# A change to a kernel

A Trainium2 kernel in raw Bass. Each change is traced through the code before it is run; then its result is given, and at the end why.

## The inputs

From the reference program:

~~~python
D_MODEL = 1024
BATCH = 1
SEQ = 256
DEPTH = 1
RWKV_WIDTH = D_MODEL // 2
RWKV_HEAD = 64
RWKV_HEADS = RWKV_WIDTH // RWKV_HEAD
DECAY_RANK = 64
AAA_RANK = 64
GATE_RANK = 128
RWKV_SPLITS = (RWKV_WIDTH, 2 * RWKV_WIDTH, 3 * RWKV_WIDTH,
               3 * RWKV_WIDTH + DECAY_RANK, 3 * RWKV_WIDTH + DECAY_RANK + AAA_RANK)
N_RWKV_COLS = 3 * RWKV_WIDTH + DECAY_RANK + AAA_RANK + GATE_RANK
LNX_EPS = 64e-5
S5_WIDTH = D_MODEL // 2
S5_GROUP = 16
S5_GROUPS = S5_WIDTH // S5_GROUP
S5_STATE = 64
STEP_MIN = 1e-3
STEP_MAX = 1e-1
N_IN_COLS = N_RWKV_COLS + S5_WIDTH + 2 * D_MODEL
D_FF = 256 * ((8 * D_MODEL // 3 + 255) // 256)
CONV_WIDTH = 3
NORM_EPS = 1e-6
DEPTH_2 = 2
CTX_LEN = 256
GRID_W = 64
GLA_HEADS = 4
GLA_KEY = D_MODEL // 2
GLA_VAL = D_MODEL
GLA_DK = GLA_KEY // GLA_HEADS
GLA_DV = GLA_VAL // GLA_HEADS
GLA_GATE_RANK = 16
GLA_TAU = 16.0
GLA_CHUNK = 64
MLA_HEADS = D_MODEL // 128
MLA_Q_RANK = 3 * D_MODEL // 8
MLA_KV_RANK = D_MODEL // 4
MLA_NOPE = 128
def setup_inputs(seed=0):
    out = dict(first_inputs(seed))
    for name, value in second_inputs(seed + 1).items():
        if name != "x":
            out[name + "_2"] = value
    return out
def setup_inputs(seed=0):
    import zlib
    import numpy as np
    out = dict(_drawn_inputs(seed))
    spreads = {}
    factors = {'b_gate': 8.0,
     'rwkv_w2': 8.0,
     'rwkv_lnx_b': 4.528,
     's5_a_re': 8.0,
     's5_b_glu': 8.0,
     'ffn_conv_b': 3.477,
     'ctx_2': 8.0,
     'c_ctx_2': 8.0,
     'b_ada_2': 6.305,
     'b_in_2': 8.0,
     'gla_wa_f_2': 8.0,
     'gla_ba_f_2': 44.443,
     'gla_wa_b_2': 8.0,
     'gla_ba_b_2': 33.67,
     'gla_norm_g_2': 8.0,
     'mla_q_norm_2': 8.0,
     'mla_kv_norm_2': 8.0,
     'mla_wuq_2': 8.0,
     'mla_wukv_2': 6.327,
     'mla_wo_2': 6.447,
     'conv_dw_2': 2.856,
     'conv_db_2': 8.0,
     'conv_ln_g_2': 35.404,
     'conv_ln_b_2': 64.0,
     'ffn_db_2': 8.0}
    for name, (base, spread) in spreads.items():
        noise = np.random.default_rng([zlib.crc32(name.encode()), seed]).standard_normal(out[name].shape)
        drawn = base * np.exp(spread * noise) if base else spread * noise
        out[name] = __import__('jax').numpy.asarray(drawn.astype(out[name].dtype))
    for name, factor in factors.items():
        out[name] = (out[name] * factor).astype(out[name].dtype)
    return out
~~~

## The kernel

This version passes the check below. Parts that the changes do not touch are left out, as marked.

~~~python
from contextlib import ExitStack
import numpy as np
import concourse.bass as bass
from concourse import mybir
P = 128
F32 = mybir.dt.float32
U32 = mybir.dt.uint32
ALU = mybir.AluOpType
ACT = mybir.ActivationFunctionType
AX_X = mybir.AxisListType.X
D = 1024
DT = D // P
TX = 256
EPS = 1e-6
RW = 512
RH = 64
RT = RW // P
# ... lines 18 to 23 stand in the diff
FF1 = 2816
FT = FF1 // P
LAYERS = 2
GH, GDK, GDV = 4, 128, 256
LEVELS = 7
MH = 8
MLA_SCALE = (128 + 64) ** -0.5
ALPHA = (2.0 * LAYERS) ** 0.25
CW = 31
CPAD = (CW - 1) // 2
IN0 = dict(q=0, k=512, v=1024, r=2048, f=3072, b=3088, cq=3104, ckv=3488, kr=3744, ca=3808, cg=4832, gate=5856)
# ... lines 35 to 40 left out
SLAB = 8
# ... lines 42 to 60 left out
def shape_tables():
# ... lines 62 to 92 left out
    part = np.zeros((P, P))
    part[[64 * e + s for e in range(2) for s in swapped(64)], np.arange(P)] = 1
    return one, np.concatenate(mats + masks + [rope, twice.astype(np.float32), part.astype(np.float32)], 1)
ONE_NAMES = ["ident", "blk64", "low16 up16", "lowoff id64", "up64 upd64", "strips"]
# ... lines 97 to 142 left out
class Steps:
    def __init__(self, sem, table):
        self.sem, self.table, self.n = sem, table, 0
    def step(self, name=None):
        self.n += 1
        if name is not None:
            self.table[name] = (self.sem, self.n)
        return 1
def build(nc, t_in, out, known):
    table, stream, slab_last, job_of = {}, [], {}, {}
    ctx = ExitStack()
    with ctx:
        total = 53200
        sb = ctx.enter_context(nc.sbuf_tensor("sb", [P, total], F32))
        ps = ctx.enter_context(nc.psum_tensor("ps", [P, BANKS, 512], F32))
        sem = lambda n: ctx.enter_context(nc.semaphore(n))
        vector_steps, scalar_steps, pool_steps = sem("vector_steps"), sem("scalar_steps"), sem("pool_steps")
# ... lines 160 to 166 left out
        def alloc(*shape):
            n = int(np.prod(shape))
            a = sb[:, top[0]:top[0] + n]
            top[0] += n
            assert top[0] <= total, top[0]
            if len(shape) == 2:
                a = a.rearrange("p (a b) -> p a b", b=shape[1])
            elif len(shape) == 3:
                a = a.rearrange("p (a b c) -> p a b c", b=shape[1], c=shape[2])
            return a
# ... lines 177 to 179 left out
        C = {n: one[:, i, :] for i, n in enumerate(ONE_NAMES)}
        C["ones"] = alloc(P)
        for n in ONE_NAMES[2:5]:
            C[n.split()[0]], C[n.split()[1]] = C[n][:, 0:64], C[n][:, 64:128]
# ... lines 184 to 189 stand in the diff
            c = PCOL[(key, i)] if (key, i) in PCOL else PCOL[key + (i,)]
            return par[:, c:c + n]
        pe = act = ve = po = None
        names = dict(loaded, V=vector_steps, A=scalar_steps, G=pool_steps, T=tensor_jobs)
        T, A, V, G = (Steps(x, table) for x in "TAVG")
        def step_of(step):
            if not known:
                return tensor_jobs, 1
            return names[known[step][0]], known[step][1]
        def at(step):
            return step_of(step)[1]
        block = ctx.enter_context(nc.Block())
        xT = X[:, :, 0:TX]
# ... lines 203 to 271 left out
        H = alloc(DT, 512)
# ... lines 273 to 289 left out
        S = alloc(2, GH, GDV)
# ... lines 291 to 326 left out
        acc = lambda m: conv_slot[m][:, 0:512]
        top[0] = b2_mark + FT * 512 + 8 * (TX + 2) + 4 * 512
        lnS = alloc(512)
        lnq = alloc(2, 512)
        gtc = alloc(DT, 512)
# ... lines 332 to 343 left out
        def open_job(key, hold=False):
            while jobs[0] % BANKS in held:
                jobs[0] += 1
            b = jobs[0] % BANKS
            jobs[0] += 1
            if hold:
                held.add(b)
            if b in bank_job:
                pe.wait_ge(*step_of(("free", bank_job[b])))
            bank_job[b] = key
            job_of[key] = b
            return ps[:, b, :]
        open_slabs = []
        def close_job(key):
            for s in open_slabs:
                slab_last[s] = ("job", key)
            open_slabs.clear()
            return T.step(("job", key))
        def slab_done(ins, last):
            if open_slabs and not last:
                s = open_slabs.pop()
                slab_last[s] = ("slab", s)
                ins.then_inc(tensor_jobs, T.step(("slab", s)))
        def tile(name, l, r0, c):
            i = len(stream)
            stream.append((name, l, r0, c))
            s = i // SLAB
            if i % SLAB == 0:
                pe.wait_ge(slab_loaded[s % RING], 16 * (s // RING + 1))
            if i % SLAB == SLAB - 1:
                open_slabs.append(s)
            return ring[:, s % RING, i % SLAB, :]
# ... lines 376 to 386 left out
        def project(key, name, l, ms, kt, rhs, n, ready=None):
            o = open_job(key)
            for i, c in enumerate(ms):
                for k in range(kt):
                    if ready is not None and i == 0:
                        pe.wait_ge(*step_of(ready(k)))
                    w = tile(name, l, k * P, c)
# ... lines 394 to 399 stand in the diff
            o = open_job(key)
            for k in range(kt):
                ins = pe.matmul(o[:, 0:n], C[stat], src(k), start=(k == 0), stop=(k == kt - 1))
            ins.then_inc(tensor_jobs, close_job(key))
        def a_norm(tag, src, ready=None):
            for k in range(DT):
                if ready is not None:
                    act.wait_ge(*step_of(ready(k)))
                act.activation(tmp8[:, k, :], src[:, k, :], ACT.Square).then_inc(scalar_steps, A.step((tag, "sq", k)))
            a_rstd(tag)
        def both_tables():
            act.add_instruction(mybir.InstLoadActFuncSet(name=nc.get_next_instruction_name(), engine=mybir.EngineType.Activation, act_func_set_id=LN_EXP_SET))
        def a_rstd(tag):
            both_tables()
            act.wait_ge(tensor_jobs, at(("job", (tag, "ms"))))
            act.activation(rstd[:, 0, 0:TX], bank((tag, "ms"))[:, 0:TX], ACT.Ln, bias=eps_col[:, 0:1], scale=1.0 / D).then_inc(scalar_steps, A.step(("free", (tag, "ms"))))
            act.wait_ge(scalar_steps, A.n)
            act.activation(rstd[:, 0, 0:TX], rstd[:, 0, 0:TX], ACT.Exp, scale=-0.5).then_inc(scalar_steps, A.step((tag, "rstd")))
        def t_warm():
            pe.wait_ge(vector_steps, at("ones"))
            for _ in range(WARM):
                pe.matmul(ps[:, BANKS - 1, 0:P], C["ones"], C["ones"], start=True, stop=True)
        def t_norm(tag):
            o = open_job((tag, "ms"))
            for k in range(DT):
                pe.wait_ge(scalar_steps, at((tag, "sq", k)))
                ins = pe.matmul(o[:, 0:TX], C["ones"], tmp8[:, k, :], start=(k == 0), stop=(k == DT - 1))
            ins.then_inc(tensor_jobs, close_job((tag, "ms")))
        def v_norm(tag, src, dst, gain, resid=None):
# ... lines 429 to 439 left out
        def t_proj1(which, js):
            for j in js:
                c = (NRW if which == "u" else 0) + 2 * j * P
                project((which, j), "w_in", 0, [c, c + P], DT, lambda k: h[:, k, :], TX,
                        ready=(lambda k: ("n1", "n", k)) if (which, j) == ("u", 0) else None)
# ... lines 445 to 450 left out
                act.wait_ge(tensor_jobs, at(("job", (which, j))))
                act.copy(dst, bank((which, j)).rearrange("p (a b) -> p a b", b=TX)).then_inc(scalar_steps, A.step(("free", (which, j))))
        def a_gate1(j):
            act.wait_ge(tensor_jobs, at(("job", ("g", j))))
            for e in range(2):
                act.activation(gates[:, 2 * j + e, :], bank(("g", j))[:, e * TX:(e + 1) * TX], ACT.Sigmoid,
                                      bias=pc("b_gate", 2 * j + e)).then_inc(scalar_steps, A.step(("free", ("g", j)) if e else None))
# ... lines 458 to 471 left out
                    act.wait_ge(tensor_jobs, at(("job", (n, j))))
# ... lines 473 to 476 left out
                act.wait_ge(tensor_jobs, at(("job", ("zg", j))))
# ... lines 478 to 489 left out
            act.wait_ge(tensor_jobs, at(("job", ("ss", 1))))
# ... lines 491 to 542 left out
                ve.wait_ge(tensor_jobs, at(("job", ("ss", j))))
# ... lines 544 to 572 left out
                ve.wait_ge(tensor_jobs, at(("job", ("bo", j))))
# ... lines 574 to 593 left out
                    act.wait_ge(tensor_jobs, at(("job", ("tr", n, tt))))
# ... lines 595 to 621 left out
                    ve.wait_ge(tensor_jobs, at(("job", ("gr", n, e))))
# ... lines 623 to 655 left out
            act.wait_ge(tensor_jobs, at(("job", ("ch", s, e))))
# ... lines 657 to 660 left out
            ve.wait_ge(tensor_jobs, at(("job", ("ch", s, e))))
# ... lines 662 to 664 left out
                ve.tensor_tensor(flat(mats(e, res)), flat(mats(e, res)), o, ALU.add).then_inc(vector_steps, V.step(("free", ("ch", s, e))))
# ... lines 666 to 699 left out
                act.wait_ge(tensor_jobs, at(("job", ("w", e))))
# ... lines 701 to 704 left out
                act.wait_ge(tensor_jobs, at(("job", ("tat", q))))
# ... lines 706 to 710 left out
                act.wait_ge(tensor_jobs, at(("job", ("u0", e))))
# ... lines 712 to 764 left out
                    ve.wait_ge(tensor_jobs, at(("job", ("us", c))))
# ... lines 766 to 768 left out
                    ve.wait_ge(tensor_jobs, at(("job", ("su", c))))
# ... lines 770 to 780 left out
                act.wait_ge(tensor_jobs, at(("job", ("y", c))))
# ... lines 782 to 786 left out
                act.wait_ge(tensor_jobs, at(("job", ("yv", j))))
# ... lines 788 to 804 left out
                ve.wait_ge(tensor_jobs, at(("job", ("ym", j))))
# ... lines 806 to 943 left out
                act.wait_ge(tensor_jobs, at(("job", ("bt", g))))
# ... lines 945 to 950 left out
            ve.wait_ge(tensor_jobs, at(("job", ("bu", s))))
# ... lines 952 to 954 left out
            ve.tensor_tensor(fwd2, bu, sin, ALU.mult).then_inc(vector_steps, V.step(("free", ("bu", s))))
# ... lines 956 to 964 left out
                ve.wait_ge(tensor_jobs, at(("job", ("ys", s // 4 - 1))))
# ... lines 966 to 979 left out
            ve.wait_ge(tensor_jobs, at(("job", ("ys", m))))
# ... lines 981 to 993 left out
                act.wait_ge(tensor_jobs, at(("job", ("gl", j))))
# ... lines 995 to 1003 left out
        def t_merge1():
# ... lines 1005 to 1009 left out
            for j in range(4):
                project(("wo", j), "w_out", 0, [2 * j * P, (2 * j + 1) * P], DT, lambda k: mixin[:, k, :], TX,
                        ready=(lambda k: ("mi", k // 2)) if j == 0 else None)
# ... lines 1013 to 1021 left out
                ins.then_inc(tensor_jobs, close_job((tag, "ms")))
# ... lines 1023 to 1025 left out
                ve.wait_ge(tensor_jobs, at(("job", ("bs", j))))
# ... lines 1027 to 1031 left out
                ve.wait_ge(tensor_jobs, at(("job", ("br", j))))
# ... lines 1033 to 1037 left out
            act.wait_ge(tensor_jobs, at(("job", (job, j))))
# ... lines 1039 to 1046 left out
        def t_ffn1():
            for m in range(FT):
                project(("up", m), "ffn_w_up", 0, [m * P, (FT + m) * P], DT, lambda k: h[:, k, :], TX,
                        ready=(lambda k: ("n3", "n", k)) if m == 0 else None)
# ... lines 1051 to 1055 left out
            for j in range(4):
                project(("dn", j), "ffn_w_down", 0, [2 * j * P, (2 * j + 1) * P], FT, lambda k: u1[:, k, :], TX,
                        ready=(lambda k: ("u1", k)) if j == 0 else None)
# ... lines 1059 to 1061 left out
        def a_ffn1():
            for m in range(FT):
                e = m % 2
                act.wait_ge(tensor_jobs, at(("job", ("up", m))))
# ... lines 1066 to 1072 left out
                for g in range(2):
                    act.activation(zb[e][:, g, :], o[:, g, :], ACT.Identity, bias=pc("conv_b", g * FT + m),
                                          scale=pc(("conv_w", 2), g * FT + m)).then_inc(scalar_steps, A.step(("free", ("up", m)) if g else None))
# ... lines 1076 to 1079 left out
            act.wait_ge(tensor_jobs, at(("job", ("n3", "ms"))))
# ... lines 1081 to 1108 left out
        def t_ada(l, j):
# ... lines 1110 to 1113 left out
            for k in range(DT):
                w = tile4("w_ada_2", l, k * P, j * 512)
                q = 32 * (k % 4)
                ins = pe.matmul(o[q:q + 32, :], cond[:, k, c0:c0 + 32], w, start=(j == 0 and k < 4), stop=(j == ADA - 1 and k >= 4),
                                skip_group_check=True)
            ins.then_inc(tensor_jobs, close_job(("ada_group", l, j)))
        ada_done = [0]
        def more_ada(n=1):
            for _ in range(n):
                t_ada(ada_done[0] // ADA, ada_done[0] % ADA)
                ada_done[0] += 1
# ... lines 1125 to 1133 left out
            act.wait_ge(tensor_jobs, at(("job", ("ada_group", l, ADA - 1))))
            act.copy(mrow, bank(("ada", l))).then_inc(scalar_steps, A.step(("free", ("ada", l))))
        def v_ada_tr(l):
            ve.wait_ge(tensor_jobs, at(("job", ("adt", l))))
# ... lines 1138 to 1143 left out
            for part in range(2):
                a0 = (3 * part + 1) * DT
                ve.tensor_scalar(mod[:, l, a0:a0 + DT, :], mod[:, l, a0:a0 + DT, :], 1.0, None, ALU.add).then_inc(vector_steps, V.step(("mod", l)))
        def a_mod(l, part, n, ready):
            act.wait_ge(vector_steps, at(("mod", l)))
            for k in range(DT):
                act.wait_ge(*step_of(ready(k)))
                for c in range(n // TX):
                    act.activation(H[:, k, c * TX:(c + 1) * TX], X[:, k, c * TX:(c + 1) * TX], ACT.Identity,
                                   bias=mod[:, l, 3 * part * DT + k, c:c + 1],
                                   scale=mod[:, l, (3 * part + 1) * DT + k, c:c + 1]).then_inc(scalar_steps, A.step(("H", l, part, k)))
# ... lines 1155 to 1163 stand in the diff
            t_gate2(l, "c")
            for hf in range(2):
                o = [open_job(("v", l, hf, tt)) for tt in range(4)]
                for k in range(DT):
                    w = tile4("w_in_2", l, k * P, IN0["v"] + hf * 512)
                    for tt in range(4):
                        ins = pe.matmul(o[tt], H[:, k, tt * P:(tt + 1) * P], w, start=(k == 0), stop=(k == DT - 1), skip_group_check=True)
                        if tt == 3:
                            slab_done(ins, k == DT - 1)
                        if k == DT - 1:
                            ins.then_inc(tensor_jobs, T.step(("job", ("v", l, hf, tt))) if tt < 3 else close_job(("v", l, hf, tt)))
        def a_gla_in(l, n):
            for m in range(4):
                act.wait_ge(tensor_jobs, at(("job", ("k", l, m))))
                if m == 0:
                    act.wait_ge(vector_steps, at(("b2_free", l)))
                act.activation(kT[:, m, :], bank(("k", l, m)), ACT.Identity, bias=pc(("b_in", l, "k"), m)).then_inc(scalar_steps, A.step(("free", ("k", l, m))))
            act.wait_ge(tensor_jobs, at(("job", ("lr", l))))
            act.activation(lr, bank(("lr", l)), ACT.Identity, bias=pc(("b_in", l, "lr"), 0)).then_inc(scalar_steps, A.step(("free", ("lr", l))))
            a_gate2(l, "c")
        def v_gla_in(l, n):
            for m in range(4):
                ve.wait_ge(tensor_jobs, at(("job", ("q", l, m))))
# ... lines 1187 to 1189 left out
            ve.wait_ge(*step_of("loaded_rowsl%d" % l))
            for hf in range(2):
                for tt in range(4):
                    ve.wait_ge(tensor_jobs, at(("job", ("v", l, hf, tt))))
# ... lines 1194 to 1222 left out
                act.wait_ge(tensor_jobs, at(("job", ("gz", l, ph, d, i))))
# ... lines 1224 to 1253 left out
                ins.then_inc(tensor_jobs, close_job(("D", l, u, "cs"[w])))
# ... lines 1255 to 1269 left out
                    ins.then_inc(tensor_jobs, close_job(("at", l, u, j)))
# ... lines 1271 to 1274 left out
                ins.then_inc(tensor_jobs, close_job(("at", l, u, "d")))
# ... lines 1276 to 1280 left out
                ins.then_inc(tensor_jobs, close_job(("kt", l, u)))
# ... lines 1282 to 1290 left out
                    ins.then_inc(tensor_jobs, close_job(("S", l, u, w)))
# ... lines 1292 to 1334 left out
            act.wait_ge(tensor_jobs, at(("job", ("D", l, u, "c"))))
# ... lines 1336 to 1343 left out
                act.wait_ge(tensor_jobs, at(("job", ("D", l, u, "s"))))
# ... lines 1345 to 1356 left out
                act.wait_ge(tensor_jobs, at(("job", ("kt", l, u))))
# ... lines 1358 to 1393 left out
                    ve.wait_ge(tensor_jobs, at(("job", ("kt", l, u - 1))))
# ... lines 1395 to 1411 left out
                    po.wait_ge(tensor_jobs, at(("job", ("at", l, u - 1, 3))))
# ... lines 1413 to 1425 left out
                    ve.wait_ge(tensor_jobs, at(("job", ("at", l, u, lev // 2))))
# ... lines 1427 to 1433 left out
                ve.wait_ge(tensor_jobs, at(("job", ("at", l, u, "d"))))
# ... lines 1435 to 1441 left out
                    ve.wait_ge(tensor_jobs, at(("job", ("O", l, u, w))))
# ... lines 1443 to 1445 left out
                        ve.tensor_copy(dst, src).then_inc(vector_steps, V.step(("free", ("O", l, u, w))))
                    else:
                        ve.tensor_tensor(dst, dst, src, ALU.add).then_inc(vector_steps, V.step(("free", ("O", l, u, w))))
# ... lines 1449 to 1452 left out
                    ve.wait_ge(tensor_jobs, at(("job", ("S", l, u, w))))
# ... lines 1454 to 1490 left out
                act.wait_ge(tensor_jobs, at(("job", ("on", l, hd))))
# ... lines 1492 to 1497 left out
            act.wait_ge(tensor_jobs, at(("job", ("r", l, m))))
# ... lines 1499 to 1525 left out
            act.wait_ge(tensor_jobs, at(("job", ("gt", l, b, m))))
# ... lines 1527 to 1537 left out
                ve.wait_ge(tensor_jobs, at(("job", ("br2", l, b, m))))
# ... lines 1539 to 1572 left out
                act.wait_ge(tensor_jobs, at(("job", ("cq", l, m))))
                act.activation(cq[:, m, 0:n], bank(("cq", l, m))[:, 0:n], ACT.Identity, bias=pc(("b_in", l, "cq"), m)).then_inc(scalar_steps, A.step(("free", ("cq", l, m))))
            for m in range(2):
                act.wait_ge(tensor_jobs, at(("job", ("ckv", l, m))))
                act.activation(ckv[:, m, :], bank(("ckv", l, m)), ACT.Identity, bias=pc(("b_in", l, "ckv"), m)).then_inc(scalar_steps, A.step(("free", ("ckv", l, m))))
            act.wait_ge(tensor_jobs, at(("job", ("kr", l))))
# ... lines 1579 to 1583 left out
            act.wait_ge(tensor_jobs, at(("job", ("cqn", l))))
# ... lines 1585 to 1590 left out
            act.wait_ge(tensor_jobs, at(("job", ("ckvn", l))))
# ... lines 1592 to 1597 left out
        def rope(x, turned, key, name=None):
            cos, sin = two[:, TWO_ROPE:TWO_ROPE + TX], two[:, TWO_ROPE + TX:TWO_ROPE + 2 * TX]
            ve.wait_ge(tensor_jobs, at(("job", key)))
            ve.tensor_tensor(turned, bank(key)[:, 0:TX], sin, ALU.mult).then_inc(vector_steps, V.step(("free", key)))
# ... lines 1602 to 1648 left out
                act.wait_ge(tensor_jobs, at(("job", ("sc", l, hd - 2, n // P - 1))))
            act.wait_ge(tensor_jobs, at(("job", ("qn", l, hd))))
# ... lines 1651 to 1828 left out
        def v_taps(l, n, a, b):
            for t in range(a, b):
                m, j = t // CW * 2, t % CW
                ve.wait_ge(vector_steps, V.n)
                for e in range(2):
                    o_ = acc(m + e)[:, 0:n].rearrange("p (a b) -> p a b", b=TX)
                    s_ = hc(m + e)[:, 0:n // TX, j:j + TX]
                    if j == 0:
                        ve.tensor_scalar(o_, s_, pc(("conv_dw", l, j), m + e), pc(("conv_db", l), m + e), ALU.mult, ALU.add).then_inc(vector_steps, V.step())
# ... lines 1838 to 1840 left out
        def t_branch_c(l, n):
            for m in range(DT):
                if m == 1:
                    if l == 0:
                        more_ada()
                    t_ln_mean(("cl", l), n)
                if m == 4:
                    t_ln_var(("cl", l), n)
                project(("gt", l, 2, m), "w_in_2", l, [IN0["gate"] + 2 * D + m * P], DT, hr(n), n)
            for m in range(DT):
                project(("br2", l, 2, m), "conv_wo_2", l, [m * P], DT, lambda k: acc(k)[:, 0:n], n,
                        ready=(lambda k: ("csilu", l, k)) if m == 0 else None)
        def a_branch_c(l, n):
            for m in range(DT):
                if m == 2:
# ... lines 1856 to 1868 stand in the diff
            ins = pe.matmul(o[:, 0:n], C["ones"], lnS[:, 0:n], start=True, stop=True)
            ins.then_inc(tensor_jobs, close_job((tag, "mean")))
        def v_ln_sum(tag, buf, n, k):
            ve.wait_ge(vector_steps, V.n)
            if k == 1:
                ve.tensor_tensor(lnS[:, 0:n], buf(0)[:, 0:n], buf(1)[:, 0:n], ALU.add).then_inc(vector_steps, V.step((tag, "sum")))
# ... lines 1875 to 1912 stand in the diff
            ve.tensor_scalar(buf(k)[:, 0:n], buf(k)[:, 0:n], pc(gain, k), pc(beta, k), ALU.mult, ALU.add).then_inc(vector_steps, V.step((tag, "out", k)))
        def Xk(k):
            return X[:, k, :]
        def t_wout(l, n):
# ... lines 1917 to 1943 stand in the diff
                    t_ada_tr(1)
# ... lines 1945 to 1950 stand in the diff
                e = m % 2
                act.wait_ge(vector_steps, at(("z2pads", l)))
                if m >= 2:
                    act.wait_ge(vector_steps, at(("u2", l, m - 2)))
                for g in range(2):
                    key = ("fu", l, m) if n == TX else ("fu", l, m, g)
                    act.wait_ge(tensor_jobs, at(("job", key)))
                    o = bank(key)[:, g * TX:(g + 1) * TX] if n == TX else bank(key)
                    o = o.rearrange("p (a b) -> p a b", b=TX)
                    act.copy(z2[e][:, g, 0:c, 1:TX + 1], o).then_inc(scalar_steps, A.step())
                    act.activation(zb2[e][:, g, 0:n].rearrange("p (a b) -> p a b", b=TX), o, ACT.Identity,
                                          bias=pc(("ffn_db", l), g * FT + m), scale=pc(("ffn_dw", l, 1), g * FT + m)).then_inc(scalar_steps, A.step(("free", key)))
                table[("z2", l, m)] = table[("free", key)]
# ... lines 1964 to 1968 left out
        def a_silu2(l, n, m):
            act.wait_ge(vector_steps, at(("cz", l, m)))
            act.activation(zb2[m % 2][:, 0, 0:n], zb2[m % 2][:, 0, 0:n], ACT.Silu).then_inc(scalar_steps, A.step(("si", l, m)))
# ... lines 1972 to 2001 left out
        def _(tensor):
# ... lines 2003 to 2036 left out
            more_ada()
            t_merge1()
            more_ada()
            t_norm("n3")
            t_ffn1()
            for l in range(LAYERS):
                n = 512 if l == 0 else TX
                t_gla_in(l, n)
                t_gla(l)
                t_gla_out(l, n)
                t_branch(l, n, 0, "gla_wo_2", lambda k: O[:, k, 0:n], ahead=2, ready=lambda k: ("yo", l, k))
                t_mla(l, n)
# ... lines 2049 to 2061 stand in the diff
        def _(scalar):
            nonlocal act
            act = scalar
            act.wait_ge(vector_steps, at("consts"))
            a_norm("n1", xT, ready=lambda k: "loaded_x%d" % (k // 4))
# ... lines 2067 to 2085 left out
            a_merge1()
            a_norm("n3", xT, ready=lambda k: ("n2", "res", k))
            a_ffn1()
            for l in range(LAYERS):
                n = 512 if l == 0 else TX
# ... lines 2091 to 2098 stand in the diff
                a_branch(l, n, 0, gt)
# ... lines 2100 to 2111 stand in the diff
            ve = vector
            ve.memset(C["ones"], 1.0).then_inc(vector_steps, V.step("ones"))
            ve.memset(eps_col[:, 0:1], EPS).then_inc(vector_steps, V.step())
            ve.memset(eps_col[:, 1:2], LNX_EPS).then_inc(vector_steps, V.step())
            ve.memset(eps_col[:, 2:3], 1.0).then_inc(vector_steps, V.step("consts"))
# ... lines 2117 to 2149 left out
            table[("b2_free", 0)] = table[("n4", "res", DT - 1)]
            for l in range(LAYERS):
# ... lines 2152 to 2154 left out
                v_gla_out(l, n)
                v_branch(l, n, 0, gt, None)
                v_mla(l, n)
                v_branch(l, n, 1, gtm, gtmp)
                for k in range(DT):
# ... lines 2160 to 2170 stand in the diff
            nonlocal po
            po = gpsimd
            po.wait_ge(loaded["par"], at("loaded_par"))
            po.dma_start(flat(cond), t_in["cond"]).then_inc(loaded["cond"], 16)
            po.dma_start(flat_of(s5b), t_in["s5b"]).then_inc(loaded["s5"], 16)
# ... lines 2176 to 2179 left out
            po.dma_start(X[:, :, TX:512], t_in["ctx"]).then_inc(loaded["ctx"], 16)
            po.wait_ge(vector_steps, at(("b2_free", 0)))
            for l in range(LAYERS):
# ... lines 2183 to 2191 left out
        def _(sp):
# ... lines 2193 to 2202 left out
            sp.wait_ge(vector_steps, at((("l2", LAYERS - 1), "out", DT - 1)))
            sp.dma_start(out, X[:, :, 0:TX]).then_inc(out_stored, 16)
# ... lines 2205 to 2267 left out
def make(new, known, n_slabs):
    nc = new()
    shapes = dict(_SHAPES, w=(n_slabs, P, SLAB, P))
    t_in = {n: nc.dram_tensor(f"in_{n}", s, F32, kind="ExternalInput").ap() for n, s in shapes.items()}
    out = nc.dram_tensor("out_xt", (P, DT, TX), F32, kind="ExternalOutput").ap()
    stream, table = build(nc, t_in, out, known)
    return nc, stream, table
def kernel(**inputs):
# ... lines 2276 to 2278 left out
    _, stream, table = make(new, {}, 1024)
    nc, stream, _ = make(new, table, len(stream) // SLAB)
# ... lines 2281 to 2284 left out
~~~

## The check

Each version is built for the chip and then run in the instruction-level simulator with its race detector on. The run must end, and the outputs must be finite and agree with the reference within bounds. A version can fail by a data race, a semaphore race, a deadlock, NaN or inf, wrong values, a read of memory that it has not written, or a refusal by the build. The simulator fills memory that was never written with NaN and refuses most reads of bytes that still belong to an earlier tile.

## Change 1, to the kernel above

~~~diff
--- before.py
+++ after.py
@@ -18,6 +18,7 @@
 NRW = 3 * RW + 64 + 64 + 128
 NRT = NRW // P
 LNX_EPS = 64e-5
+PIVOT = 4
 LN_EXP_SET = 6
 LOG_DECAY = float(np.exp(-0.5))
 S5_TILES = 16
@@ -184,6 +185,7 @@
         mod = alloc(LAYERS, 48, 2)
         X = alloc(DT, 512)
         eps_col = alloc(4)
+        coef = alloc(LAYERS * 2, 2 * DT, 2)
         cond = alloc(DT, CONDW)
         base_top = top[0]
         def pc(key, i=0, n=1):
@@ -394,6 +396,17 @@
                     ins = pe.matmul(o[:, i * n:(i + 1) * n], w, rhs(k), start=(k == 0), stop=(k == kt - 1))
                     slab_done(ins, i == len(ms) - 1 and k == kt - 1)
             ins.then_inc(tensor_jobs, close_job(key))
+        def project_across(jobs_, name, l, kt, rhs, n, ready):
+            o = [open_job(key) for key, _ in jobs_]
+            for k in range(kt):
+                pe.wait_ge(*step_of(ready(k)))
+                for j, (key, ms) in enumerate(jobs_):
+                    for i, c in enumerate(ms):
+                        w = tile(name, l, k * P, c)
+                        ins = pe.matmul(o[j][:, i * n:(i + 1) * n], w, rhs(k), start=(k == 0 and i == 0), stop=(k == kt - 1), skip_group_check=True)
+                        slab_done(ins, k == kt - 1)
+                    if k == kt - 1:
+                        ins.then_inc(tensor_jobs, T.step(("job", key)) if j < len(jobs_) - 1 else close_job(key))
         def bank(key):
             return ps[:, job_of[key], :]
         def ones_sum(key, src, kt, n, stat="ones"):
@@ -1155,9 +1168,9 @@
         def hr(n):
             return lambda k: H[:, k, 0:n]
         def t_gla_in(l, n):
-            for m in range(4):
-                project(("k", l, m), "w_in_2", l, [IN0["k"] + m * P], DT, hr(512), 512,
-                        ready=(lambda k: ("H", l, 0, k)) if m == 0 else None)
+            project_across([(("k", l, m), [IN0["k"] + m * P]) for m in range(2)], "w_in_2", l, DT, hr(512), 512, lambda k: ("H", l, 0, k))
+            for m in range(2, 4):
+                project(("k", l, m), "w_in_2", l, [IN0["k"] + m * P], DT, hr(512), 512)
             project(("lr", l), "w_in_2", l, ["lr"], DT, hr(512), 512)
             for m in range(4):
                 project(("q", l, m), "w_in_2", l, [IN0["q"] + m * P], DT, hr(n), n)
@@ -1856,13 +1869,14 @@
                     a_ln_sq(("cl", l), acc, n)
                 if m == 4:
                     a_ln_rs(("cl", l), n)
+                if m == DT - 1:
+                    for k in range(DT):
+                        act.wait_ge(vector_steps, at((("cl", l), "nrm", k)))
+                        act.activation(acc(k)[:, 0:n], acc(k)[:, 0:n], ACT.Silu, bias=pc(("conv_ln_b", l), k),
+                                              scale=pc(("conv_ln_g", l), k)).then_inc(scalar_steps, A.step(("csilu", l, k)))
                 act.wait_ge(tensor_jobs, at(("job", ("gt", l, 2, m))))
                 act.activation(gtc[:, m, 0:n], bank(("gt", l, 2, m))[:, 0:n], ACT.Sigmoid,
                                       bias=pc(("b_in", l, "gate"), 2 * DT + m)).then_inc(scalar_steps, A.step(("free", ("gt", l, 2, m))))
-            for k in range(DT):
-                act.wait_ge(vector_steps, at((("cl", l), "nrm", k)))
-                act.activation(acc(k)[:, 0:n], acc(k)[:, 0:n], ACT.Silu, bias=pc(("conv_ln_b", l), k),
-                                      scale=pc(("conv_ln_g", l), k)).then_inc(scalar_steps, A.step(("csilu", l, k)))
         def t_ln_mean(tag, n):
             pe.wait_ge(vector_steps, at((tag, "sum")))
             o = open_job((tag, "mean"))
@@ -1875,38 +1889,145 @@
             elif k > 1:
                 ve.tensor_tensor(lnS[:, 0:n], lnS[:, 0:n], buf(k)[:, 0:n], ALU.add).then_inc(vector_steps, V.step((tag, "sum")))
         def t_ln_var(tag, n):
+            pe.wait_ge(vector_steps, at((tag, "sqsum")))
             o = open_job((tag, "var"))
-            for k in range(DT):
-                pe.wait_ge(scalar_steps, at((tag, "sq", k)))
-                ins = pe.matmul(o[:, 0:n], C["ones"], lnq[:, k % 2, 0:n], start=(k == 0), stop=(k == DT - 1))
-                ins.then_inc(tensor_jobs, T.step((tag, "sqread", k)) if k < DT - 1 else close_job((tag, "var")))
+            pe.matmul(o[:, 0:n], C["ones"], lnS[:, 0:n], start=True, stop=True).then_inc(tensor_jobs, close_job((tag, "var")))
         def a_ln_sq(tag, buf, n):
             for k in range(DT):
                 act.wait_ge(vector_steps, at((tag, "cen", k)))
-                if k >= 2:
-                    act.wait_ge(tensor_jobs, at((tag, "sqread", k - 2)))
-                act.activation(lnq[:, k % 2, 0:n], buf(k)[:, 0:n], ACT.Square).then_inc(scalar_steps, A.step((tag, "sq", k)))
+                if k >= 3:
+                    act.wait_ge(vector_steps, at((tag, "sqread", k - 2)))
+                act.activation((lnq[:, k % 2] if k else lnS)[:, 0:n], buf(k)[:, 0:n], ACT.Square).then_inc(scalar_steps, A.step((tag, "sq", k)))
+        def v_ln_sqsum(tag, n, k):
+            ve.wait_ge(scalar_steps, at((tag, "sq", k)))
+            ve.wait_ge(vector_steps, V.n)
+            ve.tensor_tensor(lnS[:, 0:n], lnS[:, 0:n], lnq[:, k % 2, 0:n], ALU.add).then_inc(vector_steps, V.step((tag, "sqread", k)))
+            table[(tag, "sqsum")] = table[(tag, "sqread", k)]
         def a_ln_rs(tag, n):
             both_tables()
             act.wait_ge(tensor_jobs, at(("job", (tag, "var"))))
             act.activation(lnS[:, 0:n], bank((tag, "var"))[:, 0:n], ACT.Ln, bias=eps_col[:, 0:1], scale=1.0 / D).then_inc(scalar_steps, A.step(("free", (tag, "var"))))
             act.wait_ge(scalar_steps, A.n)
             act.activation(lnS[:, 0:n], lnS[:, 0:n], ACT.Exp, scale=-0.5).then_inc(scalar_steps, A.step((tag, "rs")))
-        def v_ln(tag, buf, n, gain=None, beta=None):
+        def v_ln(tag, buf, n):
             ve.wait_ge(vector_steps, V.n)
             ve.wait_ge(tensor_jobs, at(("job", (tag, "mean"))))
             for k in range(DT):
                 ve.scalar_tensor_tensor(out=buf(k)[:, 0:n], in0=bank((tag, "mean"))[:, 0:n], scalar=-1.0 / D, in1=buf(k)[:, 0:n],
                                                 op0=ALU.mult, op1=ALU.add).then_inc(vector_steps, V.step((tag, "cen", k)))
+                if k >= 3:
+                    v_ln_sqsum(tag, n, k - 2)
             table[("free", (tag, "mean"))] = table[(tag, "cen", DT - 1)]
+            for k in (DT - 2, DT - 1):
+                v_ln_sqsum(tag, n, k)
             ve.wait_ge(scalar_steps, at((tag, "rs")))
-            ve.wait_ge(vector_steps, V.n)
             for k in range(DT):
                 ve.tensor_tensor(buf(k)[:, 0:n], buf(k)[:, 0:n], lnS[:, 0:n], ALU.mult).then_inc(vector_steps, V.step((tag, "nrm", k)))
-                if gain is not None and k:
-                    v_affine(tag, buf, n, gain, beta, k - 1)
-            if gain is not None:
-                v_affine(tag, buf, n, gain, beta, DT - 1)
+            ve.wait_ge(vector_steps, V.n)
+        def t_ln_pivot(tag, n):
+            pe.wait_ge(vector_steps, at((tag, "sum")))
+            o = open_job((tag, "pivot"))
+            pe.matmul(o[:, 0:n], C["ones"], lnS[:, 0:n], start=True, stop=True).then_inc(tensor_jobs, close_job((tag, "pivot")))
+        def t_ln_close(tag, n, fill=None):
+            pe.wait_ge(vector_steps, at((tag, "rest")))
+            o = open_job((tag, "delta"))
+            pe.matmul(o[:, 0:n], C["ones"], lnS[:, 0:n], start=True, stop=False, skip_group_check=True)
+            pe.wait_ge(vector_steps, at((tag, "sqsum")))
+            ov = open_job((tag, "var"))
+            pe.matmul(ov[:, 0:n], C["ones"], lnq[:, 0, 0:n], start=True, stop=False, skip_group_check=True)
+            if fill is not None:
+                fill()
+            pe.wait_ge(vector_steps, at((tag, "cen", DT - 1)))
+            pe.matmul(o[:, 0:n], C["ones"], X[:, DT - 1, 0:n], start=False, stop=True, skip_group_check=True).then_inc(
+                tensor_jobs, T.step(("job", (tag, "delta"))))
+            pe.wait_ge(scalar_steps, at((tag, "sq", DT - 1)))
+            pe.matmul(ov[:, 0:n], C["ones"], gtc[:, DT - 1, 0:n], start=False, stop=True, skip_group_check=True).then_inc(
+                tensor_jobs, close_job((tag, "var")))
+        def a_ln_close(tag, n, nxt):
+            for k in range(DT):
+                act.wait_ge(vector_steps, at((tag, "cen", k)))
+                act.activation(gtc[:, k, 0:n], X[:, k, 0:n], ACT.Square).then_inc(scalar_steps, A.step((tag, "sq", k)))
+            both_tables()
+            act.wait_ge(tensor_jobs, at(("job", (tag, "delta"))))
+            act.activation(lnq[:, 1, 0:n], bank((tag, "delta"))[:, 0:n], ACT.Square, scale=1.0 / D).then_inc(scalar_steps, A.step((tag, "delta2")))
+            act.wait_ge(vector_steps, at((tag, "var")))
+            act.activation(lnS[:, 0:n], lnq[:, 1, 0:n], ACT.Ln, bias=eps_col[:, 0:1]).then_inc(scalar_steps, A.step())
+            act.wait_ge(scalar_steps, A.n)
+            act.activation(lnS[:, 0:n], lnS[:, 0:n], ACT.Exp, scale=-0.5).then_inc(scalar_steps, A.step((tag, "rs")))
+            if nxt is None:
+                return
+            a = coef[:, 2 * nxt[0] + nxt[1]]
+            for k in range(DT):
+                act.wait_ge(vector_steps, at((tag, "nrm", k)))
+                for c in range(n // TX):
+                    cols = slice(c * TX, (c + 1) * TX)
+                    act.activation(H[:, k, cols], X[:, k, cols], ACT.Identity, bias=a[:, DT + k, c:c + 1],
+                                   scale=a[:, k, c:c + 1]).then_inc(scalar_steps, A.step(("H", *nxt, k)))
+        def v_coef(l, part, gain, beta):
+            a = coef[:, 2 * l + part]
+            up = mod[:, l, (3 * part + 1) * DT:(3 * part + 2) * DT, :]
+            by = lambda key: pc(key, 0, DT).unsqueeze(2).to_broadcast([P, DT, 2])
+            ve.tensor_tensor(a[:, 0:DT, :], up, by(gain), ALU.mult).then_inc(vector_steps, V.step())
+            ve.tensor_tensor(a[:, DT:2 * DT, :], up, by(beta), ALU.mult).then_inc(vector_steps, V.step())
+            ve.wait_ge(vector_steps, V.n)
+            ve.tensor_tensor(a[:, DT:2 * DT, :], a[:, DT:2 * DT, :], mod[:, l, 3 * part * DT:(3 * part + 1) * DT, :], ALU.add).then_inc(vector_steps, V.step(("coef", l, part)))
+        def v_ln_close(l, n, jobname, gate, tag, gain, beta, nxt):
+            if nxt is not None:
+                v_coef(*nxt, gain, beta)
+            for m in range(DT):
+                ve.tensor_scalar(X[:, m, 0:n], X[:, m, 0:n], ALPHA, None, ALU.mult).then_inc(vector_steps, V.step())
+            ve.wait_ge(vector_steps, V.n)
+            def off_pivot(k):
+                ve.scalar_tensor_tensor(out=X[:, k, 0:n], in0=bank((tag, "pivot"))[:, 0:n], scalar=-1.0 / (PIVOT * P), in1=X[:, k, 0:n],
+                                                op0=ALU.mult, op1=ALU.add).then_inc(vector_steps, V.step((tag, "cen", k)))
+                table[("free", (tag, "pivot"))] = table[(tag, "cen", k)]
+            def off_mean(k):
+                ve.scalar_tensor_tensor(out=X[:, k, 0:n], in0=bank((tag, "delta"))[:, 0:n], scalar=-1.0 / D, in1=X[:, k, 0:n],
+                                                op0=ALU.mult, op1=ALU.add).then_inc(vector_steps, V.step((tag, "off", k)))
+                table[("free", (tag, "delta"))] = table[(tag, "off", k)]
+            for m in range(DT - 2):
+                v_resid(l, n, jobname, gate, m)
+                if m < PIVOT:
+                    v_ln_sum(tag, Xk, n, m)
+            ve.wait_ge(tensor_jobs, at(("job", (tag, "pivot"))))
+            ve.wait_ge(vector_steps, V.n)
+            for k in range(DT - 2):
+                off_pivot(k)
+            ve.wait_ge(vector_steps, V.n)
+            ve.tensor_tensor(lnS[:, 0:n], X[:, 4, 0:n], X[:, 5, 0:n], ALU.add).then_inc(vector_steps, V.step())
+            v_resid(l, n, jobname, gate, DT - 2)
+            ve.wait_ge(vector_steps, V.n)
+            off_pivot(DT - 2)
+            ve.wait_ge(vector_steps, V.n)
+            ve.tensor_tensor(lnS[:, 0:n], lnS[:, 0:n], X[:, DT - 2, 0:n], ALU.add).then_inc(vector_steps, V.step((tag, "rest")))
+            for k in range(1, DT - 1):
+                ve.wait_ge(scalar_steps, at((tag, "sq", k)))
+                ve.wait_ge(vector_steps, V.n)
+                ve.tensor_tensor(lnq[:, 0, 0:n], gtc[:, 0, 0:n] if k == 1 else lnq[:, 0, 0:n], gtc[:, k, 0:n], ALU.add).then_inc(vector_steps, V.step((tag, "sqsum")))
+            v_resid(l, n, jobname, gate, DT - 1)
+            ve.wait_ge(vector_steps, V.n)
+            off_pivot(DT - 1)
+            ve.wait_ge(tensor_jobs, at(("job", (tag, "delta"))))
+            off_mean(0)
+            ve.wait_ge(tensor_jobs, at(("job", (tag, "var"))))
+            ve.wait_ge(scalar_steps, at((tag, "delta2")))
+            ve.scalar_tensor_tensor(out=lnq[:, 1, 0:n], in0=bank((tag, "var"))[:, 0:n], scalar=1.0 / D, in1=lnq[:, 1, 0:n],
+                                            op0=ALU.mult, op1=ALU.subtract).then_inc(vector_steps, V.step((tag, "var")))
+            table[("free", (tag, "var"))] = table[(tag, "var")]
+            off_mean(1)
+            off_mean(2)
+            ve.wait_ge(scalar_steps, at((tag, "rs")))
+            for k in range(DT):
+                ve.wait_ge(vector_steps, at((tag, "off", k)))
+                ve.tensor_tensor(X[:, k, 0:n], X[:, k, 0:n], lnS[:, 0:n], ALU.mult).then_inc(vector_steps, V.step((tag, "nrm", k)))
+                if k + 3 < DT:
+                    off_mean(k + 3)
+                if nxt is None and k:
+                    v_affine(tag, Xk, n, gain, beta, k - 1)
+            for k in range(DT - 1 if nxt is None else 0, DT):
+                if nxt is not None:
+                    ve.wait_ge(scalar_steps, at(("H", *nxt, k)))
+                v_affine(tag, Xk, n, gain, beta, k)
             ve.wait_ge(vector_steps, V.n)
         def v_affine(tag, buf, n, gain, beta, k):
             ve.wait_ge(vector_steps, at((tag, "nrm", k)))
@@ -1917,27 +2038,25 @@
             for m in range(DT):
                 project(("wo2", l, m), "w_out_2", l, [m * P], DT, lambda k: Y[:, k, 0:n], n,
                         ready=(lambda k: ("Y", l, 2, k)) if m == 0 else None)
-        def v_resid(l, n, jobname, gate, tag):
-            for m in range(DT):
-                ve.tensor_scalar(X[:, m, 0:n], X[:, m, 0:n], ALPHA, None, ALU.mult).then_inc(vector_steps, V.step())
-            ve.wait_ge(vector_steps, V.n)
-            for m in range(DT):
-                ve.wait_ge(tensor_jobs, at(("job", (jobname, l, m))))
-                for c in range(n // TX):
-                    ve.scalar_tensor_tensor(out=X[:, m, c * TX:(c + 1) * TX], in0=bank((jobname, l, m))[:, c * TX:(c + 1) * TX],
-                                                    scalar=mod[:, l, gate * DT + m, c:c + 1], in1=X[:, m, c * TX:(c + 1) * TX],
-                                                    op0=ALU.mult, op1=ALU.add).then_inc(vector_steps, V.step(("free", (jobname, l, m)) if c == n // TX - 1 else None))
-                v_ln_sum(tag, Xk, n, m)
+                if m == PIVOT + 1:
+                    t_ln_pivot(("l1", l), n)
+        def v_resid(l, n, jobname, gate, m):
+            ve.wait_ge(tensor_jobs, at(("job", (jobname, l, m))))
+            for c in range(n // TX):
+                ve.scalar_tensor_tensor(out=X[:, m, c * TX:(c + 1) * TX], in0=bank((jobname, l, m))[:, c * TX:(c + 1) * TX],
+                                                scalar=mod[:, l, gate * DT + m, c:c + 1], in1=X[:, m, c * TX:(c + 1) * TX],
+                                                op0=ALU.mult, op1=ALU.add).then_inc(vector_steps, V.step(("free", (jobname, l, m)) if c == n // TX - 1 else None))
         def t_ffn2(l, n):
             H_ready = lambda k: ("H", l, 1, k)
             for m in range(FT):
-                if n == TX:
-                    project(("fu", l, m), "ffn_wup_2", l, [m * P, (FT + m) * P], DT, hr(n), n,
-                            ready=H_ready if m == 0 else None)
+                if m == 0:
+                    project_across([(("fu", l, m), [m * P, (FT + m) * P])] if n == TX else [(("fu", l, m, g), [(g * FT + m) * P]) for g in range(2)],
+                                   "ffn_wup_2", l, DT, hr(n), n, H_ready)
+                elif n == TX:
+                    project(("fu", l, m), "ffn_wup_2", l, [m * P, (FT + m) * P], DT, hr(n), n)
                 else:
                     for g in range(2):
-                        project(("fu", l, m, g), "ffn_wup_2", l, [(g * FT + m) * P], DT, hr(n), n,
-                                ready=H_ready if (m, g) == (0, 0) else None)
+                        project(("fu", l, m, g), "ffn_wup_2", l, [(g * FT + m) * P], DT, hr(n), n)
                 if l == 0 and m % 2 and ada_done[0] < 2 * ADA:
                     more_ada()
                 if l == 0 and m == ADA_OUT + 1:
@@ -1945,6 +2064,8 @@
             for m in range(DT):
                 project(("fd", l, m), "ffn_wdown_2", l, [m * P], FT, lambda k: u2[:, k, 0:n], n,
                         ready=(lambda k: ("u2", l, k)) if m == 0 else None)
+                if m == PIVOT + 1:
+                    t_ln_pivot(("l2", l), n)
         def a_ffn2(l, n):
             c = n // TX
             for m in range(FT):
@@ -2049,13 +2170,9 @@
                 t_branch(l, n, 1, "mla_wo_2", lambda k: mO[:, k, 0:n], ahead=GATES_AHEAD)
                 t_branch_c(l, n)
                 t_wout(l, n)
-                t_ln_mean(("l1", l), n)
-                t_ln_var(("l1", l), n)
-                if l == 0:
-                    more_ada()
+                t_ln_close(("l1", l), n, more_ada if l == 0 else None)
                 t_ffn2(l, n)
-                t_ln_mean(("l2", l), n)
-                t_ln_var(("l2", l), n)
+                t_ln_close(("l2", l), n)
             while len(stream) % SLAB:
                 stream.append(None)
         @block.scalar
@@ -2091,8 +2208,6 @@
                 if l == 0:
                     act.wait_ge(loaded["ctx"], at("loaded_ctx"))
                     a_mod(l, 0, 512, lambda k: ("n4", "res", k))
-                else:
-                    a_mod(l, 0, 512, lambda k: (("l2", l - 1), "out", k))
                 a_gla_in(l, n)
                 a_gla(l)
                 a_gla_out(l, n)
@@ -2100,12 +2215,9 @@
                 a_mla(l, n)
                 a_branch(l, n, 1, gtm, first=2)
                 a_branch_c(l, n)
-                a_ln_sq(("l1", l), Xk, n)
-                a_ln_rs(("l1", l), n)
-                a_mod(l, 1, n, lambda k: (("l1", l), "out", k))
+                a_ln_close(("l1", l), n, (l, 1))
                 a_ffn2(l, n)
-                a_ln_sq(("l2", l), Xk, n)
-                a_ln_rs(("l2", l), n)
+                a_ln_close(("l2", l), n, (l + 1, 0) if l + 1 < LAYERS else None)
         @block.vector
         def _(vector):
             nonlocal ve
@@ -2160,11 +2272,9 @@
                     v_ln_sum(("cl", l), acc, n, k)
                 v_ln(("cl", l), acc, n)
                 v_branch(l, n, 2, gtc, gct)
-                v_resid(l, n, "wo2", 2, ("l1", l))
-                v_ln(("l1", l), Xk, n, ("ln1_g", l), ("ln1_b", l))
+                v_ln_close(l, n, "wo2", 2, ("l1", l), ("ln1_g", l), ("ln1_b", l), (l, 1))
                 v_ffn2(l, n)
-                v_resid(l, n, "fd", 5, ("l2", l))
-                v_ln(("l2", l), Xk, n, ("ln2_g", l), ("ln2_b", l))
+                v_ln_close(l, n, "fd", 5, ("l2", l), ("ln2_g", l), ("ln2_b", l), (l + 1, 0) if l + 1 < LAYERS else None)
                 table[("b2_free", l + 1)] = table[(("l2", l), "out", DT - 1)]
         @block.gpsimd
         def _(gpsimd):
~~~

### Trace

1. The diff, in order.
 - `PIVOT = 4`. `coef = alloc(LAYERS * 2, 2 * DT, 2)` adds 4·16·2 = 128 floats per partition.
 - `project_across` opens several PSUM jobs and loops over k outside. It serves k jobs 0 and 1 of `t_gla_in`, and job 0 of `t_ffn2`.
 - `a_branch_c`: the Silu block moves ahead of gate 7.
 - Conv LayerNorm: squares are summed by Vector into `lnS` (steps `sqread`, `sqsum`), with one `var` matmul.
 - X LayerNorms: new jobs `pivot` and `delta` beside `var`; `gtc` holds squares; `lnq[0]` holds the sum of squares 0..6; `lnq[1]` holds delta squared; H is written from `coef`.
 - `v_resid` becomes per tile. The callers follow, and `a_mod` for l = 1 goes.

2. Space. The growth is 512 bytes, and `assert top[0] <= total` would catch an overflow. The other sizes are left out, so no total can be formed.

3. `project_across`, l = 0: two keys with one column block each. At k=0 both matmuls have start=True, in different banks. At k=7 key 0 takes `T.step(("job", key))` and key 1 takes `close_job`. With n = TX there is one key and two halves: k=0,i=0 clears the bank's bits, and k=0,i=1 with start=False finds its columns clear and overwrites. The Trainium skill's PSUM page states exactly that for disjoint columns under one first_mm. Can an instruction get two increments? `slab_done(ins, k == kt - 1)` does nothing at k=7, and the job increments exist only at k=7. A slab that ends at k=7 stays in `open_slabs` and gets the last key, whose matmul comes after both reads. Sound.

4. Conv squares. ACT: k=0 goes to `lnS`, k=1 to lnq[1], k=2 to lnq[0], and k=3 to lnq[1] after `sqread` 1. Vector: after cen 3 it adds square 1, after cen 7 square 5, then 6 and 7. Is there a cycle? Square 3 needs cen 3 and sqread 1, and sqread 1 needs only square 1. A middle trip, square 5, needs sqread 3, issued after cen 5. Square 7 needs sqread 5, issued after cen 7. No cycle. ACT's first write of `lnS` waits for cen 0, which follows Vector's wait on job mean, so PE has finished reading `lnS`. `var` waits for `sqsum`, the last add. The `V.n` wait removed before the nrm loop is covered: `rs` follows job var, that follows sqsum, and that follows every cen.

5. The Silu block needs only nrm steps. Vector reaches those without gate 7, and PE has gt 7 independent of csilu. br2 waits on csilu afterwards, so moving gate 7's free behind the Silus closes no loop.

6. Pivot. `v_ln_sum` for m=0..3 leaves X0+X1+X2+X3 in `lnS`; `sum` names the m=3 step. PE issues the pivot matmul after wo2 job 5, while Vector needs jobs 0..5 before waiting on pivot, so both can proceed. The scale is -1/(4·128), and the ones matmul sums 512 rows. After it tiles 0..3 sum to zero, so delta needs only tiles 4..7: `lnS` = X4+X5+X6 (step `rest`), plus the matmul on X7. Overwriting `lnS` after the job pivot wait is safe.

7. Second moment. lnq[0] gets gtc 0 + gtc 1 at k=1, then k=2..6, each after `sq` k; PE adds gtc 7. Then `var` = bank/D - (delta/D)^2, matching op0 mult and op1 subtract. The subtraction is around a pivot near the mean, so cancellation stays small. Ln adds eps, Exp scales by -0.5. The values agree with a LayerNorm.

8. Waits around the close. PE: rest, sqsum, fill, cen 7, sq 7. ACT: sq 0..7, delta, vector var. Vector: pivot, wo2 6, sq 1..6, wo2 7, delta, var, delta2, rs. sq 7 waits for cen 7; delta for cen 7, behind rest, sqsum and the fill; vector var for delta2; rs for vector var. Acyclic. Banks: delta and var reuse banks of jobs about seven or eight back, wo2 jobs already released. The fill is one ada group. Its opening lines 1110 to 1113 are left out; its accumulators lie in the `("ada", l)` bank, away from delta and var.

9. Overwrites of X. `off_mean(0)` rewrites X0: ACT's sq 0 is done, as Vector has waited for later squares. `off_mean(7)` comes after `rs`, hence after sq 7, and PE's read of X7 ends with job delta. cen 7 before off 7 is carried through PE's wait on cen 7. In the nrm loop k=0 issues off 3, k=4 issues off 7; each nrm waits for its own off. With `nxt`, affine k waits for `("H", *nxt, k)`, so ACT has read X[k]. Without it, affine 0..6 run in the loop and 7 after it.

10. Does anything share the delta bank? `a_ln_close` reads it for `delta2` after job delta, and Vector's `off_mean(0)` reads it after the same job. Nothing orders these two reads. The PSUM page says ScalarE and VectorE reads of one bank and quadrant at once collide on the chip. They conflict on no data: both read, neither writes. Reuse of the bank is safe, since `free` of delta is off 7, after Vector's wait on delta2. This read pair stays an open hazard; whether the detector counts two reads cannot be read from the printed lines.

11. `gtc`, `lnS` and `lnq` are carved beyond `FT * 512 + 8 * (TX + 2) + 4 * 512`, which matches u2, z2 and zb2. ACT's first gtc write waits for cen 0, after `v_branch` read gtc. Lines 332 to 343 are left out, so a later overlay cannot be examined. `b2_free` still names the last `out`.

12. `coef`: (l,1) uses ln1 gain and beta, (l+1,0) uses ln2. Scale is up·g and bias up·beta + shift, which equals modulating the affine result. The third operation waits `V.n`. ACT's wait for nrm is a higher count on the same counter. For l=0 close two n is 512, so all H columns for layer 1 are written. mod(1) comes from the ada transpose inside ffn2; its Vector lines are left out. `pc(key, 0, DT)` needs adjacent columns; PCOL is not printed. The SBUF operands of these Vector operations span all partitions and start in the same quadrant.

13. Table sets: `delta2` uses Square after `both_tables`. The ScalarE page lists square among 1-ULP functions and says cheap functions are filler in every set. Ln and Exp follow it, so no miss shows.

14. Weighing. No cycle, missing wait or wrong factor appears. The riskiest accesses are the unordered pair of reads of the delta bank; a bank conflict there would be the first fault. Its later overwrite is closed by `ve.wait_ge(scalar_steps, at((tag, "delta2")))`. A pass is the forecast, with the read pair as the main doubt.

Verdict before the run: it passes the check (chance of passing: 70 in 100).

### Result

The version failed with a data race.

~~~text
PsumBankConflict: PSUM bank conflict (core 0): Activation READ(ps) and the earlier DVE READ(ps) both use PSUM bank 4, partitions 0-31, and nothing orders them: the earlier instruction is DVE instruction #1376 and engine Activation is only synchronized with DVE instructions through #1375.
Prior Instruction I-13275 : DVE TensorScalarPtr wait:S[tensor_jobs]>=605 out=[dt.float32@sb_set+8760:[[53200, 128], [1, 512]]] in=[dt.float32@ps_set+2048:[[4096, 128], [1, 512]], -0.0009765625, dt.float32@sb_set+8760:[[53200, 128], [1, 512]]] op0=AluOpType.mult reverse0=False op1=AluOpType.add reverse1=False apply_transpose=False is_tensor_scalar_addr=False is_scalar_tensor_tensor=True is_tensor_tensor_scan=False negate_second_output=False  update:S[vector_steps]++1
Current Instruction I-9622 : ACT Activation wait:S[tensor_jobs]>=605 out=[dt.float32@sb_set+33916:[[53200, 128], [1, 512]]] in=[dt.float32@ps_set+2048:[[4096, 128], [1, 512]], 0, 0.0009765625, 0] func=ActivationFunctionType.Square  update:S[scalar_steps]++1
~~~

## Trying a fix

Step 10 found it. DVE #1376 is `off_mean(0)` (scale -0.0009765625); I-9622 is the `delta2` Square. Both read bank 4 after `tensor_jobs` 605, with Activation synchronized only through #1375. The `delta2` wait must precede `off_mean(0)`; both closes share this code.

~~~diff
--- before.py
+++ after.py
@@ -2009,7 +2009,7 @@
             off_pivot(DT - 1)
             ve.wait_ge(tensor_jobs, at(("job", (tag, "delta"))))
+            ve.wait_ge(scalar_steps, at((tag, "delta2")))
             off_mean(0)
             ve.wait_ge(tensor_jobs, at(("job", (tag, "var"))))
-            ve.wait_ge(scalar_steps, at((tag, "delta2")))
             ve.scalar_tensor_tensor(out=lnq[:, 1, 0:n], in0=bank((tag, "var"))[:, 0:n], scalar=1.0 / D, in1=lnq[:, 1, 0:n],
                                             op0=ALU.mult, op1=ALU.subtract).then_inc(vector_steps, V.step((tag, "var")))
~~~

ACT's Square completes before Vector reads the delta bank, and all later `off_mean` calls follow that wait. `delta2` needs only the squares, cen 7 and job delta, none of which needs `off_mean(0)`, so no cycle arises. No step count or space changes. The pivot and var banks have Vector as their only reader. The remaining risk is a fault behind the first one, such as the left-out mod lines or the gain columns read by `v_coef`. Chance of passing: 85 in 100.

The patched version passed the check.

The pass confirms that waiting for `delta2` before `off_mean(0)` orders the two reads; the patched version was not run on a chip. This cures the fault in both closes and gives up the overlap of `off_mean(0)` with the Square. "must precede" is too strong: ScalarE could instead wait for `(tag, "off", 0)` before its Square.

## Why change 1 failed

The PSUM page gives the rule: two engines may not access one bank and quadrant at once, reads against reads included. A wait by each on the producing job does not order the readers. Before the change, the `mean` bank was read by VectorE alone and the `var` bank by ScalarE alone. On a chip, the page measured this pairing raising `PSUM_COLLISION`, mostly with wrong data read; whether these two reads overlap in a given execute was not run.

The trace in hindsight. Step 10 found the exact pair and then left it open: "whether the detector counts two reads cannot be read from the printed lines". It reasoned "They conflict on no data", although the rule it had just cited covers reads against reads, so it should have closed as a fault. Step 14 repeated the pair as a doubt and forecast a pass. Its "No cycle, missing wait or wrong factor appears" is false: no wait ordered the two reads against each other.

Step 8 is right that the waits are acyclic, but it looked only at cycles and at the reuse of banks, and did not ask whether two engines read one bank at once.

Step 13 rests Square's place in the loaded set on a general remark about filler functions, which is weaker than a list of that set's members. Step 3's start flags agree with the PSUM page.

To carry over. When a change lets two engines access one PSUM bank in the same quadrant, check that semaphore waits order the two accesses against each other, even where both only read; a shared wait on the producing matmul does not.
